# A change to a kernel

A Trainium2 kernel in raw Bass. Each change is traced through the code before it is run; then its result is given, and at the end why.

## The inputs

From the reference program:

~~~python
D_MODEL = 2048
BATCH = 1
SEQ = 256
DEPTH = 2
DEC_BATCH = 8
DEC_SEQ = 1
PAST_LEN = 2048
PAGE_SIZE = 128
N_A_LAYERS = DEPTH // 2
N_B_LAYERS = DEPTH - N_A_LAYERS
SSM_GROUP = 16
SSM_GROUPS = D_MODEL // SSM_GROUP
SSM_STATE = 64
DT_MIN = 0.001
DT_MAX = 0.1
N_HEADS = 16
HEAD_DIM = D_MODEL // N_HEADS
N_KV_HEADS = 4
GQA_REP = N_HEADS // N_KV_HEADS
CMP_BLOCK = 32
CMP_STRIDE = 16
CMP_PARTS = CMP_BLOCK // CMP_STRIDE
CMP_HIDDEN = HEAD_DIM
SLC_BLOCK = 64
N_SELECT = 16
WINDOW = 512
WIN_QBLOCK = 128
SLC_QBLOCK = 32
ROPE_THETA = 10000.0
ATTN_SCALE = HEAD_DIM ** -0.5
D_FF = -(-8 * D_MODEL // (3 * 256)) * 256
PLE_DIM = 256
NORM_EPS = 1e-6
NEG_INF = -1e30
FORCED_SCORE = 1e9
kernel_name = 'yoco_s5_nsa_decode_step'
~~~

## The kernel

This version passes the check below. Parts that the changes do not touch are left out, as marked.

~~~python
from contextlib import ExitStack
import concourse.bass as bass
import numpy as np
from concourse import mybir
F32, F32R, I32 = mybir.dt.float32, mybir.dt.float32r, mybir.dt.int32
ALU, ACT, AX = mybir.AluOpType, mybir.ActivationFunctionType, mybir.AxisListType
ds = bass.ds
P = 128
D, TP, TS, DEPTH = 2048, 256, 8, 2
T = TP + TS
KC = D // P
FF = 5632
# ... lines 13 to 15 left out
GRP, ST = 16, 64
NQ = 64
# ... lines 18 to 23 left out
MAGIC = 12582912.0
# ... lines 25 to 31 left out
RING = 4
# ... lines 33 to 35 left out
SLOT = UK * UN
def shape_constants():
# ... lines 38 to 51 left out
    out["iota"] = np.tile(np.arange(16, dtype=f), (P, 1))
    par = (np.arange(P) // GRP) % 2
    cm = np.zeros((P, 2, 2), f)
    cm[np.arange(P), 0, par], cm[np.arange(P), 1, par] = 1, -1
# ... lines 56 to 72 left out
class Sbuf:
    def __init__(self, nc, base):
        self.nc, self.at = nc, base
    def __call__(self, name, shape, dtype=F32, at=None):
# ... lines 77 to 81 left out
        assert where + size <= 229344, (name, where + size)
        return self.nc.alloc_sbuf_tensor_at(name, list(shape), dtype, offset=where)
def trunk_kernel(nc, io, out):
    sem_of = {}
    stack = ExitStack()
    def sem(name):
        if name not in sem_of:
            sem_of[name] = stack.enter_context(nc.semaphore(name))
        return sem_of[name]
    sb = Sbuf(nc, 16512)
# ... lines 92 to 98 left out
    WH = sb("w_head", [P, RING, SLOT], F32R)
    wl_at = sb.at
    WL = sb("w_rest", [P, RING, SLOT], F32R)
# ... lines 102 to 118 left out
    ONES = sb("ones", [P, P])
    IDENT = sb("ident", [P, P])
    ROPET = sb("ropet", [P, 2, T])
    EPSB = sb("eps_bias", [P, 8])
    PT = sb("page_table", [1, P], I32)
    region = sb.at
    NMIX, NFFN, NPLE, NKV_GAIN, NFIN = (0, 1), (2, 3), (4, 5), 6, 7
    ROWS_H, ROWS_L, rl_at = [None, None], [None, None], None
    NROW = P + 2
    ROWS_H[0] = sb("rows_head0", [P, TAPS // 2, 2, NROW], F32R)
    rl_at = sb.at
    ROWS_L[1] = sb("rows_rest1", [P, TAPS // 2, 2, NROW], F32R)
    ROWS_H[1] = sb("rows_head1", [P, TAPS // 2, 2, NROW], F32R)
    ROWS_L[0] = sb("rows_rest0", [P, TAPS // 2, 2, NROW], F32R, at=xl_at)
    W2K = sb("w2k", [P, 2, P])
    FIN = sb("ssm_last", [P, 2, NQ, 1 + TS])
    tail_at = sb.at
    W2V = sb("w2v", [P, P])
    GEL = sb("cmp_hidden", [P, 2 * P])
    CMPO = sb("cmp_out", [P, 2 * P])
    ROPC = sb("ropec", [P, 2, P])
# ... lines 140 to 145 stand in the diff
    BCT = sb("bc_t", [P, 2, 4, P])
    CMASK = sb("cmask", [P, 2, 2])
    IOTA = sb("iota16", [P, 16])
    gb_at = sb.at
    GB = sb("turned", [P, 2, 2, TP])
    M12 = sb("prod_pool", [P, 2, 2, TP])
    HNC = sb("normed_chunk", [P, 2, T])
    RTMP = sb("rope_tmp", [P, 2 * P], at=rt_at)
    ARGA = sb("turns_hi", [P, NQ, 16], at=ph_at)
    ARGB = sb("turns_lo", [P, NQ, 16], at=pl_at)
    XRI = sb("state_ri", [P, 2, 2, 2, T], at=hn_at)
    TAB = sb("sines", [P, 2, 2, 2, TP], at=zb_at)
    YF = sb("y_full", [P, KC, T], at=xh_at)
    TAPS_NEXT = sb("taps_next", [P, 2, SLOT], at=xh_at + 8 * T * 4)
    OUTS = sb("states_out", [NQ, 2 * (1 + TS), P], at=tail_at)
    XN = sb("x_nat", [P, 2, D], at=region)
    PN = sb("p_nat", [P, DEPTH, 2, PLE], at=region)
    PS_ = sb("p_nat_s", [TS, DEPTH, PLE], at=region + 4096)
    XS = sb("x_nat_s", [TS, D], at=rl_at)
    VEC = sb("vec_nat", [P, 2, P], at=rl_at + 8192)
    AN = sb("a_nat", [NQ, 3, P], at=rl_at + 9216)
    LD = sb("logdt_nat", [NQ, 2], at=rl_at + 10752)
    S0 = sb("s0_nat", [P, 2, 4, P], at=rl_at + 10784)
    TAPS_FIRST = sb("taps_first", [P, RING, SLOT], at=xh_at)
# ... lines 170 to 175 stand in the diff
    KVT = sb("kv_t", [P, 6, G, T], at=region)
    QT = sb("q_t", [P, NH, T], at=region + 6 * 4 * T * 4)
    sb.at = att_at
    VNAT = sb("v_rows", [P, 2, 2, G * DH])
    KCP = sb("k_cmp_p", [P, 64])
# ... lines 181 to 195 left out
    sb.at = scratch
# ... lines 197 to 200 left out
    RTW = sb("new_scores", [P, 2, TS * G])
# ... lines 202 to 214 left out
    at = sb.at
    sb.at = 16512 + KC * T * 4
# ... lines 217 to 219 left out
    BD = sb("own_head", [P, TS * G])
# ... lines 221 to 230 left out
    assert sb.at <= xl_at + KC * T * 4
    YN = sb("y_rows", [P, 2, D], at=region)
    YS = sb("y_rows_s", [TS, D], at=region + 2 * D * 4)
    sb.at = at
    PSUM = stack.enter_context(nc.psum_tensor("psum", [P, 8, 512], F32))
# ... lines 236 to 276 left out
    raw_ready = [sem(f"raw_ready{k}") for k in range(RING)]
    units_used, head_done, rest_done = sem("units_used"), sem("head_done"), sem("rest_done")
    free_a, free_b = sem("free_a"), sem("free_b")
    x_done, sq_done, ssq_done = sem("x_done"), sem("sq_done"), sem("ssq_done")
    norm_sum, rt_done, rstd_done = sem("norm_sum"), sem("rt_done"), sem("rstd_done")
    hn_done, xh_done, xl_done = sem("hn_done"), sem("xh_done"), sem("xl_done")
    glu_sig, prod_done, hh_done, hl_done = (sem(n) for n in ("glu_sig", "prod_done", "hh_done", "hl_done"))
# ... lines 284 to 291 stand in the diff
    cmp_tp, cmp_head, cmp_rest, cmp_part, cmp_gelu, cmp_mm2, cmp_out, cmp_kept, rope_part = (
        sem(n) for n in ("cmp_tp", "cmp_head", "cmp_rest", "cmp_part", "cmp_gelu", "cmp_mm2", "cmp_out", "cmp_kept", "rope_part"))
    pool_t1, dve_ks, pool_fs, act_abs, act_tab = (sem(n) for n in ("pool_t1", "dve_ks", "pool_fs", "act_abs", "act_tab"))
    hn_chunk, pe_bu, pe_xs_first, pe_xs, act_x, pool_rot, dve_n, dve_g, dve_scan, pool_der, dve_n2, dve_h, pool_hs, pe_y, pool_fin = (
        sem(n) for n in ("hn_chunk", "pe_bu", "pe_xs_first", "pe_xs", "act_x", "pool_rot", "dve_n", "dve_g", "dve_scan", "pool_der", "dve_n2", "dve_h", "pool_hs", "pe_y", "pool_fin"))
    shift_stored = sem("shift_stored")
    y_sum, y_gelu, b_prod, arg_ready, stored = (sem(n) for n in ("y_sum", "y_gelu", "b_prod", "arg_ready", "stored"))
    def load_unit(sp, u, src, first=False):
        if not (u.known and u.n < RING) and not first:
            sp.wait_ge(rest_done, u.n - (RING - 1))
        sp.dma_start(RAW[:, u.slot, :].rearrange("p (k n) -> p k n", k=src.shape[1]), src).then_inc(raw_ready[u.slot], 16)
    def split_head(act, u):
        act.wait_ge(raw_ready[u.slot], 16 * u.turn)
        if not (u.known and u.n < TAP_UNITS + RING):
            act.wait_ge(units_used, u.n - (RING - 1) - TAP_UNITS)
        nc.scalar.activation(WH[:, u.slot, :], RAW[:, u.slot, :], ACT.Copy).then_inc(head_done, 1)
    def split_rest(dve, u):
        dve.wait_ge(head_done, u.n + 1)
        nc.vector.tensor_tensor(WL[:, u.slot, :], RAW[:, u.slot, :], WH[:, u.slot, :].bitcast(F32),
                                ALU.subtract).then_inc(rest_done, 1)
    def group_matmuls(pe, ph, i, c0, kunits, bank, heads, rests, ready):
        for ku in range(kunits):
            u = Unit(ph.base, ph.per, i, c0 + ku)
            pe.wait_ge(rest_done, u.n + 1)
            for kk in range(UK):
# ... lines 317 to 319 left out
                for n in range(4):
                    w = slice(kk * UN + n * P, kk * UN + (n + 1) * P)
                    o = PSUM[:, bank + n, 0:T]
                    nc.tensor.matmul(o, WH[:, u.slot, w], heads[:, k, :], start=k == 0, stop=False)
                    nc.tensor.matmul(o, WH[:, u.slot, w], rests[:, k, :], start=False, stop=False)
                    last = nc.tensor.matmul(o, WL[:, u.slot, w], heads[:, k, :], start=False,
                                            stop=k == UK * kunits - 1)
            last.then_inc(units_used, 1)
    NORMS = {"mix0": 0, "ffn0": 1, "ple0": 2, "kv": 3, "ffn1": 4, "ple1": 5, "fin": 6}
# ... lines 329 to 331 left out
    def norm_bank(name):
        return PSUM[:, SUM_BANK if name == "mix0" else 0, 0:T]
    def rms_pe(pe, name):
        k = NORMS[name]
        pe.wait_ge(free_a, by_name[NEXT_PHASE[name]].groups if name in NEXT_PHASE else ngr)
        for j in range(4):
            pe.wait_ge(ssq_done, 4 * (k - 1) + j + 1)
            last = nc.tensor.matmul(norm_bank(name), ONES[:, :], SSQ[:, j, :], start=j == 0, stop=j == 3)
        last.then_inc(norm_sum, 1)
    def rms_act(act, name):
        k = NORMS[name]
        nc.scalar.activation(EPSB[:, 3:4], EPSB[:, 0:1], ACT.Sqrt)
        act.wait_ge(norm_sum, k + 1)
        nc.scalar.activation(RT[:, :], norm_bank(name), ACT.Sqrt, scale=1.0 / D, bias=EPSB[:, 0:1]).then_inc(rt_done, 1)
    def rms_dve(dve, name):
        k = NORMS[name]
        dve.wait_ge(rt_done, k + 1)
        nc.vector.reciprocal(RSTD[:, :], RT[:, :]).then_inc(rstd_done, 1)
        dve.wait_ge(rstd_done, k + 1)
    def norm_act(act, name, used=None):
# ... lines 352 to 354 left out
        for c in range(KC):
            act.wait_ge(hn_done, n + c + 1)
            nc.scalar.activation(XH[:, c, :], HN[:, c % 4, :], ACT.Copy).then_inc(xh_done, 1)
    def norm_dve(dve, name, gain):
        m = XLS.get(name)
        def rest(c):
            dve.wait_ge(xh_done, m + c + 1)
            nc.vector.tensor_tensor(XL[:, c, :], HN[:, c % 4, :], XH[:, c, :].bitcast(F32),
                                    ALU.subtract).then_inc(xl_done, 1)
# ... lines 364 to 373 left out
    def square_act(act, k, chunks, done, count):
        act.wait_ge(done, count)
# ... lines 376 to 380 left out
    def weight(name, i, half):
        def cols(w, at, rows=None):
# ... lines 383 to 385 left out
        if name == "glu":
            return cols(io["ssm_w_glu"][0], i * UN + half * D)
# ... lines 388 to 418 left out
        def body(i, wait=True):
# ... lines 420 to 456 left out
    def start_sp(sp):
        sp.dma_start(IDENT[:, :], io["k_ident"]).then_inc(ld["const"], 16)
        for k, name in enumerate(("ssm_a_re", "ssm_a_im")):
            sp.dma_start(AN[:, k, :], io[name][0].rearrange("(q e) p -> q (e p)", e=2)).then_inc(ld["ssm"], 16)
        sp.dma_start(LD[:, :], io["ssm_log_dt"][0].rearrange("(q e) -> q e", e=2)).then_inc(ld["ssm"], 16)
        sp.dma_start(PT[:, :], io["page_table"].rearrange("(o b) n -> o (b n)", o=1)).then_inc(ld["pt"], 16)
        sp.dma_start(IOTA[:, :], io["k_iota"]).then_inc(ld["iota"], 16)
        for k, name in enumerate(("state_ssm_re", "state_ssm_im")):
            sp.dma_start(S0[:, k, :, :], io[name][0].rearrange("(k b) (q e) p -> (b q) k (e p)", b=2, e=2)).then_inc(ld["s0"], 16)
        sp.wait_ge(ld["pt"], 16)
    def start_pool_loads(pool):
        def rows(x, n):
            return x.rearrange("(c p) -> c p", p=P) if n == 1 else x.rearrange("l (c p) -> (l c) p", p=P)
        for name, at in (("norm_mix_g", 0), ("norm_ffn_g", 32), ("norm_ple_g", 64)):
            pool.dma_start(VEC[at:at + 32, 0, :], rows(io[name], 2)).then_inc(ld["vec"], 16)
        for name, at in (("norm_kv_g", 96), ("norm_final_g", 112)):
            pool.dma_start(VEC[at:at + 16, 0, :], rows(io[name], 1)).then_inc(ld["vec"], 16)
        for name, at, n in (("ssm_d", 0, 16), ("ssm_b_glu", 16, 32)):
            pool.dma_start(VEC[at:at + n, 1, :], rows(io[name], 2)).then_inc(ld["vec"], 16)
        for name, at in (("cmp_k_b1", 48), ("cmp_v_b1", 49)):
            pool.dma_start(VEC[at:at + 1, 1, :], io[name].rearrange("(a p) -> a p", a=1)).then_inc(ld["vec"], 16)
        pool.dma_start(CMASK[:, :, :], io["k_cmask"]).then_inc(ld["late"], 16)
        pool.dma_start(W2K[:, 0, :], io["cmp_k_w2"]).then_inc(ld["late"], 16)
        pool.dma_start(W2K[:, 1, 0:64], io["cmp_k_w2"][:, 64:128]).then_inc(ld["late"], 16)
        pool.dma_start(W2K[:, 1, 64:128], io["cmp_k_w2"][:, 0:64]).then_inc(ld["late"], 16)
        pool.dma_start(W2V[:, :], io["cmp_v_w2"]).then_inc(ld["late"], 16)
        pool.dma_start(ROPC[:, :, :], io["k_ropec"]).then_inc(ld["late"], 16)
        pool.dma_start(ROPET[:, :, :], io["k_ropet"]).then_inc(ld["late"], 16)
    SUM_BANK = 3
    def x_bank(c):
        return 4 + c % 3
    def start_pe(pe):
        def turn(bank, ins):
            for src, at in ins:
# ... lines 491 to 493 left out
        def x_job(c):
            if c % 4 == 0:
                pe.wait_ge(ld_x[c // 4], 32 if c == 0 else 16)
            if c >= 3:
                if c - 3 < X_BY_DVE:
                    pe.wait_ge(x_evac_dve, c - 2)
                else:
# ... lines 501 to 534 stand in the diff
        nc.vector.memset(EPSB[:, 1:2], -HALFPI).then_inc(ones_done, 1)
        nc.vector.memset(CMPO[:, :], 0.0)
        dve.wait_ge(ld["ssm"], L_SSM)
        nc.vector.tensor_copy(AN[:, 2, :].rearrange("q (e p) -> q e p", e=2),
                              LD[:, :].unsqueeze(2).to_broadcast([NQ, 2, ST])).then_inc(par_dve, 1)
        dve.wait_ge(tp_done, 1)
        nc.vector.tensor_copy(PR[:, 0:3, :], PSUM[:, 7, 0:3 * NQ].rearrange("p (k q) -> p k q", k=3)).then_inc(tp_evac, 1)
        for c in range(X_BY_DVE):
# ... lines 543 to 561 stand in the diff
            act.dma_start(XN[:, :, sl], io["x_prompt"][0].rearrange("(q p) d -> p q d", p=P)[:, :, sl]).then_inc(ld_x[q], 16)
            if q == 0:
                act.dma_start(XS[:, :], io["x_sample"].rearrange("b o d -> (b o) d")).then_inc(ld_x[0], 16)
        for u in range(RING):
            act.dma_start(TAPS_FIRST[:, u, :].rearrange("p (t h) -> p t h", h=P),
                          w1[0][8 * u:8 * u + 8].rearrange("t d h -> d t h")).then_inc(raw_ready[u], 16)
# ... lines 568 to 578 stand in the diff
        act.wait_ge(x_evac_dve, X_BY_DVE)
# ... lines 580 to 604 stand in the diff
        par_steps[0] += 1
        ins.then_inc(arg_ready, 1)
        dve.wait_ge(arg_ready, par_steps[0])
    def tt_par(dve, o, a, b, op):
        link_par(dve, nc.vector.tensor_tensor(o, a, b, op))
    def rounded_par(dve, o, a, tmp):
        link_par(dve, nc.vector.tensor_scalar(tmp, a, MAGIC, -MAGIC, ALU.add, ALU.add))
        tt_par(dve, o, a, tmp, ALU.subtract)
    def small(k):
        return PSF[:, k, :]
    def par(k):
        return PR[:, k, :]
    def turns_step_dve(dve):
        V, s, r = nc.vector, small, par
        dve.wait_ge(par_act, 1)
        V.tensor_tensor(s(0), r(3), r(0), ALU.mult).then_inc(par_dve, 1)
        tt_par(dve, s(1), r(3), r(1), ALU.mult)
        link_par(dve, V.tensor_scalar(s(2), s(1), INV2PI, MAGIC, ALU.mult, ALU.add))
        link_par(dve, V.tensor_scalar(s(2), s(2), -MAGIC, None, ALU.add))
        link_par(dve, V.scalar_tensor_tensor(out=s(3), in0=s(2), scalar=-TWOPI_A, in1=s(1), op0=ALU.mult, op1=ALU.add))
        link_par(dve, V.scalar_tensor_tensor(out=s(3), in0=s(2), scalar=-TWOPI_B, in1=s(3), op0=ALU.mult, op1=ALU.add))
        link_par(dve, V.tensor_scalar(s(4), s(3), INV2PI, None, ALU.mult))
        link_par(dve, V.tensor_scalar(s(4), s(4), 0.5, -0.5, ALU.min, ALU.max))
        link_par(dve, V.tensor_scalar(s(6), s(4), 0.25, None, ALU.add))
        link_par(dve, V.tensor_scalar(s(7), s(6), MAGIC, -MAGIC, ALU.add, ALU.add))
# ... lines 630 to 646 stand in the diff
            tt_par(dve, o, a, b, op)
        dve.wait_ge(par_act, 4)
        tt(r(7), r(4), r(6), ALU.mult)
        tt(r(8), r(4), r(5), ALU.mult)
        link_par(dve, V.tensor_scalar(s(1), r(7), -1.0, None, ALU.add))
        tt(s(2), r(0), r(0), ALU.mult)
        tt(s(3), r(1), r(1), ALU.mult)
        tt(s(2), s(2), s(3), ALU.add)
        link_par(dve, V.reciprocal(s(2), s(2)))
        tt(s(3), s(1), r(0), ALU.mult)
        tt(s(6), r(8), r(1), ALU.mult)
        tt(s(3), s(3), s(6), ALU.add)
        tt(r(9), s(3), s(2), ALU.mult)
        tt(s(3), r(8), r(0), ALU.mult)
# ... lines 661 to 666 stand in the diff
        tt(tmp[0], re, h_re, ALU.mult)
        tt(tmp[1], im, h_im, ALU.mult)
        tt(tmp[2], re, h_im, ALU.mult)
        tt(tmp[3], im, h_re, ALU.mult)
# ... lines 671 to 677 stand in the diff
    def carried_at(p, t, h):
        at = 2 * P + TS * (2 * t + h)
        return mm_bank(p + LEAD if p < NPAIR - 1 else NITEM - 1), slice(at, at + TS)
    def mm_bank(k):
        return 2 if k % 2 == 0 else 7
# ... lines 683 to 688 left out
        at = 32 * (2 * (p % 2) + t)
        return slice(at, at + 32)
    def head_rows(k, u, g):
        return ROWS_H[k % 2][:, :, g, 32 * u:32 * u + 32].rearrange("p s (q n) -> p s q n", n=8)
    def rest_rows(k, u, g):
        return ROWS_L[k % 2][:, :, g, 32 * u:32 * u + 32].rearrange("p s (q n) -> p s q n", n=8)
# ... lines 695 to 710 left out
    def load_next_taps(sp, at):
        for u in range(at, at + 2):
            if u >= 2:
                sp.wait_ge(rest_done, RING + u - 1)
            sp.dma_start(TAPS_NEXT[:, u % 2, :].rearrange("p (t h) -> p t h", h=P),
                         w1[1][8 * u:8 * u + 8].rearrange("t d h -> d t h")).then_inc(raw_ready[u], 16)
# ... lines 717 to 725 left out
    def stage1_sp(sp):
# ... lines 727 to 737 left out
        sp.dma_start(PN[:, :, :, :], io["p_prompt"].rearrange("l o (q p) d -> p l (o q) d", p=P)).then_inc(ld["p"], 16)
        sp.dma_start(PS_[:, :, :], io["p_sample"].rearrange("l b o d -> b l (o d)")).then_inc(ld["p"], 16)
    def turn_pages_pe(pe, k, lo, hi):
        if k >= NITEM:
            return
        for m in range(lo, hi):
            u, g, n = m // 2, m % 2, 8 * k + m
            if g == 0:
                pe.wait_ge(page_ready[u], 64 * (k + 1))
            if n >= 2:
                pe.wait_ge(cmp_rest, n - 1)
            for q in range(4):
                last = nc.tensor.transpose(PSUM[:, n % 2, q * P:(q + 1) * P], RAW[:, u, 256 * q + g * DH:256 * q + (g + 1) * DH], IDENT[:, :])
            last.then_inc(cmp_tp, 1)
    def taps_pe(pe, k, part):
# ... lines 753 to 760 left out
        if k % (2 * NKV) == 0:
            pe.wait_ge(rest_done, RING * (k // (2 * NKV)) + part + 1)
        o = PSUM[:, mm_bank(k), 0:2 * P]
        for t in range(8 * part, 8 * part + 8):
            w = slice(t % 8 * P, (t % 8 + 1) * P)
            sh = t // 16
            hi, lo = (r[k % 2][:, t % 16, :, sh:sh + P] for r in (ROWS_H, ROWS_L))
            nc.tensor.matmul(o, WH[:, part, w], hi, start=t == 0, stop=False)
            nc.tensor.matmul(o, WH[:, part, w], lo, start=False, stop=False)
            last = nc.tensor.matmul(o, WL[:, part, w], hi, start=False, stop=t == TAPS - 1)
        last.then_inc(cmp_part, 1)
    def second_pe(pe, k):
        if not 0 <= k < NITEM:
            return
        bank, at = second_at(k)
        pe.wait_ge(cmp_gelu, k + 1)
        if bank == SECOND_BANK:
            if k >= 1:
                pe.wait_ge(cmp_out, k)
            else:
                pe.wait_ge(ld["late"], L_LATE)
# ... lines 782 to 791 left out
    def turn_bc_pe(pe, c):
# ... lines 793 to 795 left out
        done = 2 * c - 1 + LEAD - 1
        if done >= 1:
            pe.wait_ge(cmp_out, done)
# ... lines 799 to 822 left out
    def carried_pe(pe, p, t, done):
# ... lines 824 to 831 left out
        last.then_inc(done, 1)
# ... lines 833 to 843 left out
                last = nc.tensor.matmul(PSUM[r, Y_BANK, 0:T], BCT[:, c % 2, 2 + h, r], XRI[:, p % 2, t, h, :], start=h == 0, stop=h == 1)
        last.then_inc(pe_y, 1)
    def stage1_pe(pe):
        for k in range(NITEM):
            p = k - LEAD
# ... lines 849 to 854 stand in the diff
            taps_pe(pe, k, 2)
            turn_pages_pe(pe, k + 1, 4, 6)
            if k == NITEM - 1:
                turn_embeds_pe(pe, DEPTH, 2 * DEPTH)
                second_pe(pe, k - 1)
# ... lines 860 to 862 left out
            turn_pages_pe(pe, k + 1, 6, 8)
# ... lines 864 to 870 left out
    def turn_embeds_pe(pe, lo, hi):
        pe.wait_ge(ld["p"], 32)
# ... lines 873 to 880 left out
    def heads_act(act, k, lo, hi):
        if k >= NITEM:
            return
        for m in range(lo, hi):
            n = 8 * k + m
            act.wait_ge(cmp_tp, n + 1)
            if m == 0 and k >= 2:
                act.wait_ge(cmp_part, 4 * (k - 1))
            nc.scalar.activation(head_rows(k, m // 2, m % 2), page_rows(n), ACT.Copy).then_inc(cmp_head, 1)
    def take_x_act(act, p):
# ... lines 891 to 896 left out
        nc.scalar.activation(XRI[:, p % 2, :, :, 0:TP], PSUM[:, BU_BANK:BU_BANK + 2, :].rearrange("p t (h n) -> p t h n", h=2), ACT.Copy)
        act.wait_ge(pe_xs, p + 1)
        bank, at = carried_at(p, 0, 0)
        nc.scalar.activation(XRI[:, p % 2, :, :, TP:T], PSUM[:, bank, at.start:at.start + 4 * TS].rearrange("p (t h n) -> p t h n", t=2, h=2),
                             ACT.Copy).then_inc(act_x, 1)
# ... lines 902 to 923 left out
    def keep_act(act, k):
# ... lines 925 to 930 left out
        else:
# ... lines 932 to 934 left out
            nc.scalar.activation(CMPO[0:NCMP, :], PSUM[0:NCMP, bank, at:at + 2 * P], ACT.Copy).then_inc(cmp_out, 1)
# ... lines 936 to 943 left out
    def take_bc_act(act, c):
# ... lines 945 to 949 left out
        nc.scalar.activation(BCT[:, c % 2, :, :], PSUM[:, SECOND_BANK, :].rearrange("p (k n) -> p k n", k=4), ACT.Copy).then_inc(bct_done, 1)
    def split_taps_act(act, u):
        act.wait_ge(raw_ready[u], 32)
        act.wait_ge(cmp_part, 4 * (2 * NKV - 1) + u + 1)
        nc.scalar.activation(WH[:, u, :], TAPS_NEXT[:, u % 2, :], ACT.Copy).then_inc(head_done, 1)
    def split_taps_dve(dve, u):
        dve.wait_ge(head_done, RING + u + 1)
        nc.vector.tensor_tensor(WL[:, u, :], TAPS_NEXT[:, u % 2, :], WH[:, u, :].bitcast(F32), ALU.subtract).then_inc(rest_done, 1)
# ... lines 958 to 960 left out
    def y_head_act(act, c):
        nc.scalar.activation(XL[:, c, :], YF[:, c, :], ACT.Copy).then_inc(xh_done, 1)
    def y_rest_dve(dve, c):
        dve.wait_ge(xh_done, c + 1)
        nc.vector.tensor_tensor(XH[:, c, :], YF[:, c, :], XL[:, c, :].bitcast(F32), ALU.subtract).then_inc(xl_done, 1)
    def stage1_act(act):
        for k in range(NITEM):
            p = k - LEAD
            boundary, final = k == 2 * NKV - 1, k == NITEM - 1
            heads_act(act, k + 1, 0, 2)
            keep_act(act, k - 2)
            if final:
                act.wait_ge(cmp_part, 4 * (NITEM - 1))
                act.wait_ge(y_gelu, KC - 2)
                for c in range(6):
                    y_head_act(act, c)
                first_units_act(act, 0)
# ... lines 978 to 983 stand in the diff
            if final:
                heads_embeds_act(act, 0, DEPTH)
                for c in range(6, 12):
                    y_head_act(act, c)
                first_units_act(act, 1)
            heads_act(act, k + 1, 4, 6)
# ... lines 990 to 999 left out
            heads_act(act, k + 1, 6, 8)
# ... lines 1001 to 1014 left out
    def heads_embeds_act(act, lo, hi):
        act.wait_ge(pool_t1, NPAIR)
        for j in range(lo, hi):
            n = 8 * NITEM + j
            act.wait_ge(cmp_tp, n + 1)
            nc.scalar.activation(PH[:, j // 2, j % 2, :], PSUM[:, n % 2, 0:T], ACT.Copy).then_inc(cmp_head, 1)
    def rests_dve(dve, k, lo, hi):
        if k >= NITEM:
            return
        for m in range(lo, hi):
            n = 8 * k + m
            dve.wait_ge(cmp_head, n + 1)
            nc.vector.tensor_tensor(rest_rows(k, m // 2, m % 2), page_rows(n), head_rows(k, m // 2, m % 2).bitcast(F32), ALU.subtract).then_inc(cmp_rest, 1)
    def rests_embeds_dve(dve, lo, hi):
        for j in range(lo, hi):
            n = 8 * NITEM + j
            dve.wait_ge(cmp_head, n + 1)
            nc.vector.tensor_tensor(PL[:, j // 2, j % 2, :], PSUM[:, n % 2, 0:T], PH[:, j // 2, j % 2, :].bitcast(F32), ALU.subtract).then_inc(cmp_rest, 1)
    def rotate_dve(dve, k):
# ... lines 1034 to 1036 left out
        sin, cos = (ROPC[:, j, :].unsqueeze(1).to_broadcast([P, 2, P]) for j in (1, 0))
# ... lines 1038 to 1045 left out
    def round_dve(dve, p):
# ... lines 1047 to 1049 left out
        nc.vector.tensor_scalar(TAB[:, p % 2, :, 1, :], TAB[:, p % 2, :, 0, :], MAGIC, -MAGIC, ALU.add, ALU.add).then_inc(dve_ks, 1)
    def sines(p, k):
        return TAB[:, p % 2, :, k, :].unsqueeze(2).to_broadcast([P, 2, 2, TP])
# ... lines 1053 to 1062 left out
    def joined_in_dve(dve, p):
# ... lines 1064 to 1067 left out
        nc.vector.tensor_tensor(GB[:, :, 0, :], M12[:, :, 1, :], GB[:, :, 0, :], ALU.subtract)
        nc.vector.tensor_tensor(GB[:, :, 1, :], M12[:, :, 0, :], GB[:, :, 1, :], ALU.add).then_inc(dve_g, 1)
    def scans_dve(dve, p):
# ... lines 1071 to 1073 left out
        for t in range(2):
            m = PR[:, 4, 2 * p + t:2 * p + t + 1].to_broadcast([P, TP])
# ... lines 1076 to 1084 left out
    def joined_out_dve(dve, p):
# ... lines 1086 to 1090 left out
        nc.vector.tensor_tensor(x[:, :, 0, :], M12[:, :, 1, :], x[:, :, 0, :], ALU.subtract)
# ... lines 1092 to 1106 left out
    def stage1_dve(dve):
        for k in range(NITEM):
            p = k - LEAD
            boundary, final = k == 2 * NKV - 1, k == NITEM - 1
            rotated_in_dve(dve, p)
            rotate_dve(dve, k - 2)
            if p >= 2 and p % 2 == 0:
                y_sum_dve(dve, p // 2 - 1)
            joined_in_dve(dve, p)
# ... lines 1116 to 1128 stand in the diff
            if final:
                rests_embeds_dve(dve, 0, DEPTH)
                for c in range(6, 12):
                    y_rest_dve(dve, c)
                first_units_dve(dve, 1)
            if p >= -1 and p % 2 == 1:
                chunk_dve(dve, p // 2 + 1)
            rests_dve(dve, k + 1, 4, 6)
# ... lines 1137 to 1144 left out
            rests_dve(dve, k + 1, 6, 8)
# ... lines 1146 to 1153 left out
    def turns_pool(pool, p):
# ... lines 1155 to 1160 left out
        a = ARGA[:, 2 * p:2 * p + 2, :].unsqueeze(3).to_broadcast(shape)
        b = ARGB[:, 2 * p:2 * p + 2, :].unsqueeze(2).to_broadcast(shape)
        nc.gpsimd.tensor_tensor(TAB[:, p % 2, :, 0, :].rearrange("p t (a b) -> p t a b", b=16), a, b, ALU.add).then_inc(pool_t1, 1)
    def parts_pool(pool, p):
# ... lines 1165 to 1169 left out
        nc.gpsimd.tensor_tensor(f, f, TAB[:, p % 2, :, 1, :], ALU.subtract).then_inc(pool_fs, 1)
    def last_states_pool(pool, p):
# ... lines 1172 to 1174 left out
        pool.wait_ge(pool_hs, p + 1)
        nc.gpsimd.tensor_tensor(FIN[:, :, 2 * p:2 * p + 2, :].rearrange("p k t b -> p t k b"), XRI[:, p % 2, :, :, TP - 1:T],
                                ONES[:, 0:4 * (1 + TS)].rearrange("p (t k b) -> p t k b", t=2, k=2), ALU.mult).then_inc(pool_fin, 1)
    def pad_bc_pool(pool, c):
        if c >= KC:
# ... lines 1180 to 1185 stand in the diff
        for k in range(2):
            Q.tensor_tensor(CPAD[:, k, :].rearrange("p (e s) -> p e s", e=2), CN_[:, k, :].unsqueeze(1).to_broadcast([P, 2, ST]),
                            CMASK[:, k, :].unsqueeze(2).to_broadcast([P, 2, ST]), ALU.mult)
        Q.tensor_tensor(BP[:, 0, :, :], cf[0], BN[:, 0, :, :], ALU.mult)
        Q.tensor_tensor(BP[:, 1, :, :], cf[1], BN[:, 1, :, :], ALU.mult)
        Q.tensor_tensor(BP[:, 2, :, :], cf[0], BN[:, 1, :, :], ALU.mult)
        Q.tensor_tensor(BP[:, 3, :, :], cf[1], BN[:, 0, :, :], ALU.mult).then_inc(b_prod, 1)
        pool.wait_ge(b_prod, c + 1)
        bp = BPAD[:, :, :].rearrange("p k (j e h) -> p k e j h", j=4, e=2)
        for e in range(2):
            r = slice(ST * e, ST * e + ST)
            Q.tensor_tensor(bp[r, 0, e], BP[r, 0], BP[r, 1], ALU.subtract)
            last = Q.tensor_tensor(bp[r, 1, e], BP[r, 2], BP[r, 3], ALU.add)
# ... lines 1199 to 1203 left out
        pool.wait_ge(act_x, p + 1)
        pool.wait_ge(act_tab, p + 1)
        if p >= 1:
            pool.wait_ge(dve_h, p)
        nc.gpsimd.tensor_tensor(M12[:, :, :, :], states_in(p), sines(p, 0), ALU.mult).then_inc(pool_rot, 1)
# ... lines 1209 to 1214 stand in the diff
        if not 0 <= p < NPAIR:
            return
# ... lines 1217 to 1223 stand in the diff
            p = k - LEAD
            rotated_in_pool(pool, p)
            carried_pool(pool, p)
            turns_pool(pool, p + 1)
            if p % 2 == 1:
# ... lines 1229 to 1234 left out
    HID_USES, at = {}, 1
# ... lines 1236 to 1286 left out
    def glu_dve(dve):
        ph = by_name["glu"]
        def bias(i, half):
            return GW[:, ds(4 * i + (16 + 16 * half), 4)].unsqueeze(2).to_broadcast([P, 4, T])
# ... lines 1291 to 1319 left out
    def gate_act(act, name, func, hidden):
# ... lines 1321 to 1324 left out
        def b(i):
            if hidden:
                act.wait_ge(free_b, ph.groups + i + 1)
                nc.scalar.activation(HH[:, ds(4 * i, 4), :], ZB[:, :, :], ACT.Copy).then_inc(hh_done, 1)
# ... lines 1329 to 1342 left out
    def hidden_pool(pool, name):
        ph = by_name[name]
        with pool.Fori(0, ph.steps) as i:
            pool.wait_ge(hh_done, HID_USES[name] + i)
            pool.wait_ge(free_b, ph.groups + i + 1)
            nc.gpsimd.tensor_tensor(HL[:, ds(4 * i, 4), :], ZB[:, :, :], HH[:, ds(4 * i, 4), :].bitcast(F32),
                                    ALU.subtract).then_inc(hl_done, 1)
# ... lines 1350 to 1367 left out
    def keep_groups_act(act, name, dst):
        def part(half, bank, free):
            return lambda i: nc.scalar.activation(dst(2 * i + half), bank, ACT.Copy).then_inc(free, 1)
        after_units(act, name, split_head, part(0, A4, free_a), part(1, B4, free_b))
    def keep_queries_act(act):
        def part(half, bank, free):
            def f(i):
                nc.scalar.activation(QT[:, 4 * (2 * i + half):4 * (2 * i + half) + 4, :], bank, ACT.Copy).then_inc(free, 1)
                if i == 0 and half == 0:
                    act.wait_ge(ld_gate, 32)
                    act.wait_ge(wg_zero, 1)
                    nc.scalar.activation(WGH[:, :, 0:48], WGR[:, :, :], ACT.Copy).then_inc(wg_head, 1)
            return f
        after_units(act, "q", split_head, part(0, A4, free_a), part(1, B4, free_b))
    def prepare_dve(dve):
# ... lines 1383 to 1386 left out
        def b(i):
            if i == 0:
                dve.wait_ge(wg_head, 1)
                V.tensor_tensor(WGL[:, :, 0:48], WGR[:, :, :], WGH[:, :, 0:48].bitcast(F32), ALU.subtract).then_inc(wg_split, 1)
# ... lines 1391 to 1406 left out
    def ffn_act(act, l):
        rms_act(act, f"ffn{l}")
# ... lines 1409 to 1412 left out
        rms_act(act, f"ple{l}")
        norm_act(act, f"ple{l}")
        gate_act(act, f"ple{l}", ACT.Sigmoid, False)
    def ffn_dve(dve, l):
        rms_dve(dve, f"ffn{l}")
# ... lines 1418 to 1421 left out
        rms_dve(dve, f"ple{l}")
# ... lines 1423 to 1427 left out
    class Steps:
        def __init__(self, name, steps):
            self.sem, self.steps, self.made = sem(name), steps, 0
        def made_by(self, ins, step):
            assert self.steps[self.made] == step, (step, self.steps[self.made])
            self.made += 1
            ins.then_inc(self.sem, 1)
        def wait(self, eng, step):
            eng.wait_ge(self.sem, self.steps.index(step) + 1)
    fs_tp, fs_used = sem("fs_tp"), sem("fs_used")
# ... lines 1438 to 1440 left out
    def states_pe(pe, lo, hi):
# ... lines 1442 to 1445 left out
        for j in range(lo, hi):
            if j >= 4:
                pe.wait_ge(fs_used, j - 3)
            for m in range(4 * j, min(4 * j + 4, n)):
                k, b = divmod(m, 1 + TS)
                last = nc.tensor.transpose(PSUM[0:NQ, fs_bank(j), (m % 4) * P:(m % 4 + 1) * P], FIN[:, k, :, b], IDENT[:, :])
            last.then_inc(fs_tp, 1)
    def states_dve(dve, lo, hi):
        for j in range(lo, hi):
            m = min(4, 2 * (1 + TS) - 4 * j)
            dve.wait_ge(fs_tp, j + 1)
            V.tensor_copy(OUTS[:, 4 * j:4 * j + m, :], PSUM[0:NQ, fs_bank(j), 0:m * P].rearrange("q (b s) -> q b s", s=P)).then_inc(fs_used, 1)
# ... lines 1458 to 1475 left out
    att_ready = [sem(f"att_ready{k}") for k in range(RING)]
    att_used = sem("att_used")
    ld_gate, ld_masks, ld_taps, ld_kc, ld_vc, gates_moved = (
        sem(n) for n in ("ld_gate", "ld_masks", "ld_taps", "ld_kc", "ld_vc", "gates_moved"))
    rows_stored = sem("rows_stored")
# ... lines 1481 to 1521 left out
    at_const, wg_zero, wg_head, wg_split, gates_done, gate_sig = (
        sem(n) for n in ("at_const", "wg_zero", "wg_head", "wg_split", "gates_done", "gate_sig"))
    raw_done, turned_done, part_done = sem("raw_done"), sem("turned_done"), sem("part_done")
    sw_done, sw_used, rope_cos, rope_done, new_done = (sem(n) for n in ("sw_done", "sw_used", "rope_cos", "rope_done", "new_done"))
    nt_done, nt_used, nat_stored = sem("nt_done"), sem("nt_used"), sem("nat_stored")
# ... lines 1527 to 1576 left out
    def rope_dve(dve, j):
        dst = ROPED[j]
        cos, sin = (ROPET[:, k, 0:TP].unsqueeze(1).to_broadcast([P, 4, TP]) for k in range(2))
# ... lines 1580 to 1674 left out
    def prompt_values_act(act):
        pc_pe.wait(act, "v second")
        pc_act.made_by(nc.scalar.activation(VCP[0:NCMPP, :, :].rearrange("p g d -> p (g d)"), PSUM[0:NCMPP, SIDE[1], :], ACT.Copy), "v rows")
# ... lines 1678 to 1685 left out
    sc_done, sc_used, mx_done, nm_done, ex_done, vis_done, rs_done, rc_done, fg_done, pr_done = (
        sem("ap_" + n) for n in ("scores", "scores_used", "max", "negmax", "exp", "visible", "sum", "recip", "factor", "probs"))
    pt_done, pt_taken, pv_done, po_used = (sem("ap_" + n) for n in ("t_done", "t_taken", "pv", "out_used"))
# ... lines 1689 to 1732 left out
    def prompt_mask_dve(dve, k):
# ... lines 1734 to 1742 left out
        V.tensor_tensor(s, score_view(k), mask.unsqueeze(1).to_broadcast([P, HREP, n]), ALU.add).then_inc(sc_used, 1)
# ... lines 1744 to 1747 left out
    def prompt_probs_dve(dve, k):
# ... lines 1749 to 1751 left out
        at = 16 * (k % 2)
        dve.wait_ge(ex_done, 4 * k + 4)
        if br == 0:
            vis = CMPV[:, 2 + qt, :].unsqueeze(1).to_broadcast([P, HREP, n])
# ... lines 1756 to 1766 left out
        V.tensor_tensor(s, s, SM[:, at + 12:at + 16].unsqueeze(2).to_broadcast([P, HREP, n]), ALU.mult).then_inc(pr_done, 1)
# ... lines 1768 to 1780 left out
    def prompt_take_act(act, k):
# ... lines 1782 to 1786 left out
        nc.scalar.activation(PTP[0:w, k % 2, 0:m, :], PSUM[0:w, PROBS_BANK:PROBS_BANK + m, :], ACT.Copy).then_inc(pt_taken, 1)
    kt_taken = [sem(f"kt_taken{k}") for k in range(2)]
    ks_done, q_ready, sc_taken = sem("ks_done"), sem("q_ready"), sem("sc_taken")
    vo_taken = [sem(f"vo_taken{k}") for k in range(2)]
    sp_pe = Steps("sp_pe", ["cmp scores", "new scores", "cmp turned", "block scores", "block sums", "cmp gated turned",
# ... lines 1792 to 1795 left out
    sp_dve = Steps("sp_dve", ["cmp negmax", "new taken", "cmp probs", "sums taken", "cmp gated", "win negmax", "win probs",
                              "win kept", "slc negmax", "slc probs", "new probs", "new kept", "new added",
                              "slc kept 1", "slc kept 3", "out"])
    ch_dve = sem("ch_dve")
# ... lines 1800 to 1802 left out
    CMP_BANK, NEW_BANK, ACC_BANK = SIDE[0], SIDE[1], SIDE[0]
    def link_dve(dve, ins):
        chain[0] += 1
        ins.then_inc(ch_dve, 1)
# ... lines 1807 to 1831 left out
    def take_keys(eng, u, e):
# ... lines 1833 to 1838 left out
        else:
            nc.scalar.activation(KT[:, k, :], PSUM[:, k, :], ACT.Copy).then_inc(kt_taken[1], 1)
# ... lines 1841 to 1868 left out
    def beside_keys_pe(pe, u):
# ... lines 1870 to 1879 left out
        if u == 5:
            sp_act.wait(pe, "block scores kept")
            sp_pe.made_by(nc.tensor.matmul(PSUM[:, CMP_BANK, 288:318], SAME[:, :], DM[:, 32:62], start=True, stop=True), "block sums")
# ... lines 1883 to 2006 left out
    def attention_act(act):
# ... lines 2008 to 2021 left out
        A(VO[:, 1, :], PSUM[:, ACC_BANK + 1, :], ACT.Copy).then_inc(vo_taken[1], 1)
# ... lines 2023 to 2045 left out
    def beside_keys_dve(dve, u):
        one = DM[:, 32:62].unsqueeze(2).to_broadcast([P, 30, 30])
        other = DM[:, 32:62].unsqueeze(1).to_broadcast([P, 30, 30])
        link = lambda ins: link_dve(dve, ins)
# ... lines 2050 to 2056 left out
        if u == 6:
            sp_pe.wait(dve, "block sums")
            sp_dve.made_by(V.tensor_copy(DM[:, 32:62], PSUM[:, CMP_BANK, 288:318]), "sums taken")
            sp_dve.wait(dve, "sums taken")
# ... lines 2061 to 2098 left out
    def beside_values_dve(dve, v):
        k, stage = divmod(v, 3)
        link = lambda ins: link_dve(dve, ins)
# ... lines 2102 to 2130 left out
    def attention_dve(dve):
        link = lambda ins: link_dve(dve, ins)
# ... lines 2133 to 2139 left out
        for k in range(2):
            ins = V.tensor_tensor(RTW[:, k, :], PSUM[:, NEW_BANK, 32 * k:32 * k + 32], BD[:, :], ALU.mult)
# ... lines 2142 to 2194 left out
    def out_heads_act(act):
# ... lines 2196 to 2199 left out
        for c in range(KC):
            if c in (4, 8):
                split_head(act, Unit(ph.base, ph.per, 0, 1 + c // 4))
            nc.scalar.activation(XH[:, c, :], QT[:, c, :], ACT.Copy).then_inc(xh_done, 1)
    def out_rests_dve(dve):
# ... lines 2205 to 2208 left out
        for c in range(KC):
# ... lines 2210 to 2212 left out
            V.tensor_tensor(XL[:, c, :], QT[:, c, :], XH[:, c, :].bitcast(F32), ALU.subtract).then_inc(xl_done, 1)
    fin_tp, fin_used = sem("fin_tp"), sem("fin_used")
# ... lines 2215 to 2356 left out
~~~

## The check

Each version is built for the chip and then run in the instruction-level simulator with its race detector on. The run must end, and the outputs must be finite and agree with the reference within bounds. A version can fail by a data race, a semaphore race, a deadlock, NaN or inf, wrong values, a read of memory that it has not written, or a refusal by the build. The simulator fills memory that was never written with NaN and refuses most reads of bytes that still belong to an earlier tile.

## Change 1, to the kernel above

~~~diff
--- before.py
+++ after.py
@@ -140,6 +140,7 @@
     PR = sb("ssm_par", [P, 11, NQ])
     BN = sb("b_raw", [P, 2, 4, GRP])
     CN_ = sb("c_raw", [P, 2, ST])
+    bp_at = sb.at
     BP = sb("b_prod", [P, 4, 4, GRP])
     BPAD = sb("b_pad", [P, 2, P])
     CPAD = sb("c_pad", [P, 2, P])
@@ -170,6 +171,7 @@
     SQ = sb("squares", [P, KC, T], at=hn_at)
     PSF = sb("par_small", [P, 8, NQ], at=gb_at)
     PTMP = sb("par_tmp", [P, 2, NQ * 16], at=gb_at + 8 * NQ * 4)
+    POOLS = sb("par_pool", [P, 4, NQ], at=bp_at)
     HH = sb("hid_head", [P, FC1, T], F32R, at=region)
     HL = sb("hid_rest", [P, FC1, T], F32R, at=region + FC1 * T * 4)
     att_at = region + 6 * 4 * T * 4 + KC * T * 4
@@ -284,8 +286,8 @@
     tp_done, tp_evac = sem("tp_done"), sem("tp_evac")
     ld = {n: sem("ld_" + n) for n in ("const", "vec", "pt", "iota", "ssm", "s0", "p", "late")}
     ld_x = [sem(f"ld_x{k}") for k in range(4)]
-    x_turned, x_evac_dve, x_evac_act, sq_first, ones_done, rows_padded = (
-        sem(n) for n in ("x_turned", "x_evac_dve", "x_evac_act", "sq_first", "ones_done", "rows_padded"))
+    x_turned, x_evac_dve, x_evac_act, sq_first, ones_done, rows_padded, turns_ready = (
+        sem(n) for n in ("x_turned", "x_evac_dve", "x_evac_act", "sq_first", "ones_done", "rows_padded", "turns_ready"))
     par_act, par_dve = sem("par_act"), sem("par_dve")
     page_ready = [sem(f"page_ready{k}") for k in range(RING)]
     bc_loaded, bc_ready, bct_tp, bct_done = (sem(n) for n in ("bc_loaded", "bc_ready", "bct_tp", "bct_done"))
@@ -501,34 +503,34 @@
                     pe.wait_ge(x_evac_act, c - 2 - X_BY_DVE)
             sl = slice(c * P, (c + 1) * P)
             turn(x_bank(c), [(XN[:, 0, sl], 0), (XN[:, 1, sl], P), (XS[:, sl], 2 * P)]).then_inc(x_turned, 1)
-        def sums(g):
-            pe.wait_ge(sq_first, g + 1)
-            for c in range(4 * g, 4 * g + 4):
-                last = nc.tensor.matmul(PSUM[:, SUM_BANK, 0:T], ONES[:, :], SQ[:, c, :], start=c == 0, stop=c == KC - 1)
-            if g == 3:
-                last.then_inc(norm_sum, 1)
         pe.wait_ge(ld["const"], 16)
         pe.wait_ge(par_dve, 1)
         turn(7, [(AN[:, k, :], k * NQ) for k in range(3)]).then_inc(tp_done, 1)
         for c in range(X_BY_DVE):
             x_job(c)
+        turn_pages_pe(pe, 0, 0, 2)
         pe.wait_ge(ld["s0"], 32)
         for k in range(2):
             if k:
                 pe.wait_ge(tp_evac, 1)
             turn(2 + 5 * k, [(S0[:, k, m, :], m * P) for m in range(4)]).then_inc(tp_done, 1)
+        turn_pages_pe(pe, 0, 2, 4)
         for c in range(X_BY_DVE, KC):
             x_job(c)
-        pe.wait_ge(ones_done, 1)
-        for g in range(4):
-            sums(g)
-            turn_pages_pe(pe, 0, 2 * g, 2 * g + 2)
+        turn_pages_pe(pe, 0, 4, 8)
         pe.wait_ge(ld["vec"], L_VEC)
         pe.wait_ge(x_evac_act, KC - X_BY_DVE)
         turn(4, [(VEC[:, 0, :], 0)])
         turn(5, [(VEC[0:50, 1, :], 0)]).then_inc(tp_done, 1)
         pe.wait_ge(tp_evac, 3)
         pe.wait_ge(rows_padded, 2)
+    def square_sums_pe(pe):
+        pe.wait_ge(ones_done, 1)
+        for c in range(KC):
+            if c % 4 == 0:
+                pe.wait_ge(sq_first, c // 4 + 1)
+            last = nc.tensor.matmul(PSUM[:, SUM_BANK, 0:T], ONES[:, :], SQ[:, c, :], start=c == 0, stop=c == KC - 1)
+        last.then_inc(norm_sum, 1)
     def start_dve(dve):
         nc.vector.memset(ONES[:, :], 1.0)
         nc.vector.memset(EPSB[:, 0:1], EPS)
@@ -543,19 +545,24 @@
             dve.wait_ge(x_turned, c + 1)
             nc.vector.tensor_copy(X[:, c, :], PSUM[:, x_bank(c), 0:T]).then_inc(x_evac_dve, 1)
         turns_step_dve(dve)
+        first_rest_dve(dve, 0)
+        rests_dve(dve, 0, 0, 2)
         for k in range(2):
             dve.wait_ge(tp_done, k + 2)
             nc.vector.tensor_copy(FIN[:, k, :, 1:1 + TS].rearrange("p q b -> p b q"),
                                   PSUM[:, 2 + 5 * k, :].rearrange("p (b q) -> p b q", q=NQ)).then_inc(tp_evac, 1)
-        rests_dve(dve, 0, 0, 4)
-        turns_low_dve(dve)
+        first_rest_dve(dve, 1)
+        rests_dve(dve, 0, 2, 4)
+        first_rest_dve(dve, 2)
         rests_dve(dve, 0, 4, 6)
-        turns_high_dve(dve)
+        first_rest_dve(dve, 3)
         rests_dve(dve, 0, 6, 8)
         dve.wait_ge(tp_done, 4)
         nc.vector.tensor_copy(GV[:, :], PSUM[:, 4, 0:P])
         nc.vector.tensor_copy(GW[:, :], PSUM[:, 5, 0:50]).then_inc(tp_evac, 1)
-        rms_dve(dve, "mix0")
+    def first_rest_dve(dve, u):
+        dve.wait_ge(head_done, u + 1)
+        nc.vector.tensor_tensor(WL[:, u, :], TAPS_FIRST[:, u, :], WH[:, u, :].bitcast(F32), ALU.subtract).then_inc(rest_done, 1)
     def start_act(act):
         for q in range(4):
             sl = slice(q * 512, (q + 1) * 512)
@@ -568,11 +575,19 @@
             if u == 1:
                 act.wait_ge(tp_evac, 1)
                 nc.scalar.activation(PR[:, 3, :], PR[:, 2, :], ACT.Exp).then_inc(par_act, 1)
+        def first_head(u):
+            act.wait_ge(raw_ready[u], 16)
+            nc.scalar.activation(WH[:, u, :], TAPS_FIRST[:, u, :], ACT.Copy).then_inc(head_done, 1)
+            heads_act(act, 0, 2 * u, 2 * u + 2)
+        first_head(0)
         act.wait_ge(par_dve, 2)
         nc.scalar.activation(PR[:, 4, :], PSF[:, 0, :], ACT.Exp).then_inc(par_act, 1)
+        first_head(1)
         for c in range(X_BY_DVE, KC):
             act.wait_ge(x_turned, c + 1)
             nc.scalar.activation(X[:, c, :], PSUM[:, x_bank(c), 0:T], ACT.Copy).then_inc(x_evac_act, 1)
+        first_head(2)
+        first_head(3)
         act.wait_ge(par_dve, 3)
         nc.scalar.activation(PR[:, 5, :], PSF[:, 4, :], ACT.Sin, scale=TWOPI_IN).then_inc(par_act, 1)
         nc.scalar.activation(PR[:, 6, :], PSF[:, 5, :], ACT.Sin, scale=TWOPI_IN).then_inc(par_act, 1)
@@ -580,25 +595,17 @@
         act.wait_ge(x_evac_act, KC - X_BY_DVE)
         for g in range(4):
             nc.scalar.activation(SQ[:, 4 * g:4 * g + 4, :], X[:, 4 * g:4 * g + 4, :], ACT.Square).then_inc(sq_first, 1)
-        for u in range(RING):
-            act.wait_ge(raw_ready[u], 16)
-            nc.scalar.activation(WH[:, u, :], TAPS_FIRST[:, u, :], ACT.Copy).then_inc(head_done, 1)
-            heads_act(act, 0, 2 * u, 2 * u + 2)
-        rms_act(act, "mix0")
     def start_pool(pool):
         for r in (ROWS_L[0], ROWS_H[1]):
             nc.gpsimd.memset(r[:, :, :, P:NROW].bitcast(F32), 0.0)
         nc.gpsimd.memset(BPAD[:, :, :], 0.0).then_inc(rows_padded, 1)
         pool.wait_ge(rows_padded, 1)
-        for u in range(RING):
-            pool.wait_ge(head_done, u + 1)
-            nc.gpsimd.tensor_tensor(WL[:, u, :], TAPS_FIRST[:, u, :], WH[:, u, :].bitcast(F32), ALU.subtract).then_inc(rest_done, 1)
-            pool.wait_ge(rest_done, u + 1)
         pool.wait_ge(x_turned, KC)
         pool.wait_ge(tp_done, 4)
         nc.gpsimd.memset(ROWS_H[0][:, :, :, P:NROW].bitcast(F32), 0.0)
         nc.gpsimd.memset(ROWS_L[1][:, :, :, P:NROW].bitcast(F32), 0.0).then_inc(rows_padded, 1)
         pool.wait_ge(rows_padded, 2)
+        turns_parts_pool(pool)
     X_BY_DVE = 8
     par_steps = [0]
     def link_par(dve, ins):
@@ -630,17 +637,27 @@
         V.tensor_tensor(s(5), s(6), s(7), ALU.subtract).then_inc(par_dve, 1)
     def par_tmp(k):
         return PTMP[:, k, :].rearrange("p (q b) -> p q b", b=16)
-    def turns_low_dve(dve):
+    def turns_parts_pool(pool):
+        Q, done = nc.gpsimd, [0]
+        def link(ins):
+            done[0] += 1
+            ins.then_inc(turns_ready, 1)
+            pool.wait_ge(turns_ready, done[0])
         it = IOTA[:, :].unsqueeze(1).to_broadcast([P, NQ, 16])
-        dve.wait_ge(ld["iota"], 16)
-        tt_par(dve, par_tmp(0), small(4).unsqueeze(2).to_broadcast([P, NQ, 16]), it, ALU.mult)
-        rounded_par(dve, ARGB[:, :, :], par_tmp(0), par_tmp(1))
-    def turns_high_dve(dve):
-        it = IOTA[:, :].unsqueeze(1).to_broadcast([P, NQ, 16])
-        link_par(dve, nc.vector.tensor_scalar(small(6), small(4), 16.0, None, ALU.mult))
-        rounded_par(dve, small(1), small(6), small(7))
-        tt_par(dve, par_tmp(0), small(1).unsqueeze(2).to_broadcast([P, NQ, 16]), it, ALU.mult)
-        rounded_par(dve, ARGA[:, :, :], par_tmp(0), par_tmp(1))
+        wide = lambda a: a.unsqueeze(2).to_broadcast([P, NQ, 16])
+        def rounded(o, a, tmp):
+            link(Q.tensor_scalar(tmp, a, MAGIC, -MAGIC, ALU.add, ALU.add))
+            link(Q.tensor_tensor(o, a, tmp, ALU.subtract))
+        pool.wait_ge(par_dve, 3)
+        pool.wait_ge(ld["iota"], 16)
+        link(Q.tensor_tensor(par_tmp(0), wide(small(4)), it, ALU.mult))
+        rounded(ARGB[:, :, :], par_tmp(0), par_tmp(1))
+        link(Q.tensor_scalar(POOLS[:, 0, :], small(4), 16.0, None, ALU.mult))
+        rounded(POOLS[:, 1, :], POOLS[:, 0, :], POOLS[:, 2, :])
+        link(Q.tensor_tensor(par_tmp(0), wide(POOLS[:, 1, :]), it, ALU.mult))
+        rounded(ARGA[:, :, :], par_tmp(0), par_tmp(1))
+        assert done[0] == N_TURNS, done[0]
+    N_TURNS = 9
     def coefficients_dve(dve):
         V, s, r = nc.vector, small, par
         def tt(o, a, b, op):
@@ -661,6 +678,11 @@
         tt(s(6), s(1), r(1), ALU.mult)
         tt(s(3), s(3), s(6), ALU.subtract)
         tt(r(10), s(3), s(2), ALU.mult)
+    def carried_dve(dve):
+        r = par
+        def tt(o, a, b, op):
+            tt_par(dve, o, a, b, op)
+        dve.wait_ge(turns_ready, N_TURNS)
         re, im = (r(k).unsqueeze(2).to_broadcast([P, NQ, TS]) for k in (7, 8))
         tmp = [PTMP[:, k // 2, k % 2 * NQ * TS:(k % 2 + 1) * NQ * TS].rearrange("p (q b) -> p q b", b=TS) for k in range(4)]
         h_re, h_im = FIN[:, 0, :, 1:1 + TS], FIN[:, 1, :, 1:1 + TS]
@@ -671,7 +693,7 @@
         tt(h_re, tmp[0], tmp[1], ALU.subtract)
         tt(h_im, tmp[2], tmp[3], ALU.add)
         assert par_steps[0] == N_PAR, par_steps[0]
-    N_PAR = 39
+    N_PAR, N_COEF = 30, 24
     NPAIR, NITEM = NQ // 2, 4 * NKV
     LEAD = 1
     BU_BANK, Y_BANK, SECOND_BANK = 4, 6, 3
@@ -849,6 +871,8 @@
             taps_pe(pe, k, 0)
             turn_pages_pe(pe, k + 1, 0, 2)
             taps_pe(pe, k, 1)
+            if k == 0:
+                square_sums_pe(pe)
             turn_pages_pe(pe, k + 1, 2, 4)
             if k == NITEM - 1:
                 turn_embeds_pe(pe, 0, DEPTH)
@@ -978,6 +1002,8 @@
             heads_act(act, k + 1, 2, 4)
             if boundary:
                 split_taps_act(act, 0)
+            if k == 0:
+                rms_act(act, "mix0")
             tables_act(act, p + 1)
             if k % 2 == 0:
                 shift_act(act, *item(k)[0:2])
@@ -1116,13 +1142,17 @@
             rests_dve(dve, k + 1, 0, 2)
             if k == 0:
                 coefficients_dve(dve)
+                rests_dve(dve, k + 1, 2, 4)
+                carried_dve(dve)
+                rms_dve(dve, "mix0")
             round_dve(dve, p + 1)
             if final:
                 for c in range(6):
                     y_rest_dve(dve, c)
                 first_units_dve(dve, 0)
             scans_dve(dve, p)
-            rests_dve(dve, k + 1, 2, 4)
+            if k:
+                rests_dve(dve, k + 1, 2, 4)
             if boundary:
                 split_taps_dve(dve, 0)
             rotated_out_dve(dve, p)
@@ -1180,6 +1210,7 @@
             return
         Q = nc.gpsimd
         pool.wait_ge(bc_loaded, 64 * c + 64)
+        pool.wait_ge(arg_ready, N_COEF)
         cf = [PR[:, k, 4 * c:4 * c + 4].unsqueeze(2).to_broadcast([P, 4, GRP]) for k in (9, 10)]
         if c >= 1:
             pool.wait_ge(bct_tp, c)
@@ -1209,6 +1240,7 @@
     def carried_pool(pool, p):
         if not 0 <= p < NPAIR:
             return
+        pool.wait_ge(arg_ready, N_PAR)
         xs = XRI[:, p % 2, :, :, TP:T]
         nc.gpsimd.tensor_tensor(xs, FIN[:, :, 2 * p:2 * p + 2, 1:1 + TS].rearrange("p k t b -> p t k b"), xs, ALU.add).then_inc(pool_hs, 1)
     def rotated_out_pool(pool, p):
@@ -1217,7 +1249,6 @@
         pool.wait_ge(dve_scan, p + 1)
         nc.gpsimd.tensor_tensor(M12[:, :, :, :], GB[:, :, :, :], sines(p, 0), ALU.mult).then_inc(pool_der, 1)
     def stage1_pool(pool):
-        pool.wait_ge(arg_ready, N_PAR)
         pool.wait_ge(norm_sum, 1)
         pool.wait_ge(ld["late"], L_LATE)
         for k in range(LEAD - 1, NITEM + LEAD):
~~~

### Trace

1. The diff, hunk by hunk.
   - `bp_at`, `POOLS` [P,4,NQ] at `bp_at`: a new view over `BP`.
   - New semaphore `turns_ready`.
   - `start_pe`: page transposes of item 0 move between the x jobs. The square sums leave for `square_sums_pe` (bank 3, `norm_sum`).
   - `start_dve`: `first_rest_dve` writes WL (`rest_done`). The turns calls and `rms_dve` leave.
   - `start_act`: `first_head(u)` writes WH and calls `heads_act(act, 0, 2u, 2u+2)`; units 0 and 1 now precede the X evacuation.
   - `start_pool`: the WL work leaves and `turns_parts_pool` arrives.
   - The parameter chain is split into coefficients and `carried_dve`; `N_PAR, N_COEF = 30, 24`.
   - `stage1_pe/act/dve` at k=0: sums, `rms_*` and the carried step are inserted.
   - `pad_bc_pool` and `carried_pool` wait on `arg_ready`; the wait at the head of `stage1_pool` goes.

2. `POOLS` space. 4*64*4 = 1024 bytes, and `BP` is 4*4*16*4 = 1024 bytes, so it fits exactly. `BP` is written by `pad_bc_pool` on the same Pool engine, and every turns step is followed by `pool.wait_ge(turns_ready, done[0])`. Rows 0, 1 and 2 of `POOLS` are each written before they are read. Closed.

3. Chain counts. In `turns_step_dve`, s(1), s(2) twice, s(3) twice, s(4) twice, s(6) and s(7) make 9. In the coefficients, r7, r8, s1, three for the squares, the reciprocal, s3, s6, s3, r9, s3, s6, s3 and r10 make 15, so 24 = `N_COEF`. The carried step has four products and two combinations: 30 = `N_PAR`. On Pool: 1+2+1+2+1+2 = 9 = `N_TURNS`. All agree.

4. Does Pool's use of PTMP and small(4) collide with DVE's coefficients? DVE writes s(1), s(2), s(3) and s(6); Pool reads s(4) after `par_dve` 3 and keeps its own scalars in `POOLS`. `carried_dve` touches PTMP only after `dve.wait_ge(turns_ready, N_TURNS)`. Closed.

5. `rotated_in_pool(0)` writes M12, which lies under PTMP (gb_at+2048 to +10240, against M12 at +4096 to +8192), and it runs ahead of the `arg_ready` wait in `carried_pool`. It waits `act_tab` 1. The tables need rounded turns from `round_dve(0)`, which stands after `carried_dve` on DVE, whose last step waited for its own completion. The body of `tables_act` is left out; `act_x` 1 likewise rests on the normalised chunk, made later on DVE. No collision shows.

6. SQ at `hn_at` is now read during k=0. Pool still has `pool.wait_ge(norm_sum, 1)` before stage 1, and `rms_act` waits `norm_sum` too, so no printed writer overtakes the sums.

7. Deadlock check of the start.
   - PE does x jobs 0..7, then pages n=0,1 with no `cmp_rest` wait. Act's `first_head(0)` waits `raw_ready[0]` and `cmp_tp` 1, 2. DVE's `first_rest_dve(0)` waits `head_done` 1, and its rests wait `cmp_head` 1, 2.
   - PE pages n=2,3 wait `cmp_rest` 1, 2, which are met. Act's `first_head(1)` waits `cmp_tp` 3, 4, which come before x job 8.
   - x job 11 waits `x_evac_act` 1, after `first_head(1)`. Pages 4..7 wait `cmp_rest` 3..6, from DVE's later rests.
   - At k=0 Act's heads 2..4 of item 1 follow the sums on PE, `rms_act` follows them, and DVE takes rests 2..4 before `rms_dve`. No cycle.

8. What memory do the early heads write? `head_rows(k, u, g)` returns `ROWS_H[k % 2][:, :, g, 32 * u:32 * u + 32]`, so item 0 writes `ROWS_H[0]`. The layout has `region = sb.at`, then `ROWS_H[0] = sb("rows_head0", [P, TAPS // 2, 2, NROW], F32R)` with no `at`, so it starts at `region`. With 16 taps rows (`t % 16`) and NROW = 130 it takes 16*2*130*4 = 16640 bytes. `XN = sb("x_nat", [P, 2, D], at=region)` takes 2*2048*4 = 16384 bytes from the same start. The two overlap almost wholly.

9. Which bytes meet? Heads of u=0, g=0 write, for each s, bytes 1040*s to 1040*s+128. For s=4 that is 4160..4288. x job 8 transposes `XN[:, 0, 1024:1152]`, bytes 4096..4608, so 4160..4288 lies inside it. Job 9 (4608..5120) meets g=1 at s=4: 4160+520 = 4680..4808. In the second half of XN, s=12 gives 12480..12608, inside job 8's bytes 12288..12800.

10. Does anything order the heads after those reads? Before the change Act reached `heads_act(act, 0, ...)` only after `act.wait_ge(x_turned, c + 1)` up to c=15, so XN was dead. Now `first_head(0)` waits only `raw_ready[0]` 16 and `cmp_tp` 1 and 2. Those transposes stand on PE after x jobs 0..7 and before x jobs 8..15. The jobs 8, 9 and 10 wait `x_evac_dve` 6, 7 and 8, which DVE raises before its dependence on Act's heads. The later PE waits `cmp_rest` 1 and 2 do put heads n=0 and 1 before job 8, which makes that part an ordered overwrite: x is corrupted before it is read.

11. The second pair is not ordered even so. `first_head(1)` writes heads n=2,3 (u=1, words 32..64: for s=4, g=0 bytes 4288..4416, again inside job 8) after `cmp_tp` 3, 4. PE goes from those transposes straight to x job 8, whose wait is `x_evac_dve` 6. Act's write and PE's read of the same SBUF bytes have no edge between them. The Trainium skill, in its overview, calls unsynchronised concurrent access to one memory a real hazard.

12. The loads add another pair. XN columns 1024..2047 arrive by Act's DMAs on `ld_x[2]` and `ld_x[3]`. When `first_head(0)` runs, PE has waited only `ld_x[0]` and `ld_x[1]`, for c=0..7. Issuing those DMAs earlier on Act is not completion; the DMA page of the Trainium skill says that the completion semaphore is the ordering a kernel author has. The heads' write at 4160 covers bytes that the DMA writes there, so the order rests on Act's wait for `raw_ready[0]` 16, raised by a load that Act issued later on its queue.

13. Pool's pads of `ROWS_H[0]` keep `pool.wait_ge(x_turned, KC)`, which shows that the overlay requires XN to be finished. DVE's rests go to `ROWS_L[0]` at `xl_at`, away from XN.

14. Weighing. The overlay of `ROWS_H[0]` on XN is certain from the printed addresses, and no schedule orders heads 2,3 against x job 8. Wrong x values would also follow, but the race detector meets the unordered accesses first. The forecast is a data race in SBUF.

Verdict before the run: it fails with a data race (chance of passing: 4 in 100).

### Result

The version failed with a data race.

~~~text
RaceCondition: Single-core race (core 0)
WRITE(rows_head0_70) without proper synchronization with prior op READ(x_nat_100) which is PE instruction #52, but this WRITE is only synchronized with PE instructions through #47.
Prior Instruction I-9376 :  PE Matmult wait:S[x_evac_dve]>=6 out=[dt.float32@psum_set+3072:[[4096, 128], [1, 128]]] in=[dt.float32@ident_66_set:[[128, 128], [1, 128]], dt.float32@x_nat_100_set+1024:[[4096, 128], [1, 128]]] start_tensor_calc=True stop_tensor_calc=True is_transpose=True tile_size=(128, 128) tile_position=(0, 0) 
Current Instruction I-27833 : ACT Activation wait:S[cmp_tp]>=3 out=[dt.float32r@rows_head0_70_set+32:[[4160, 128], [260, 16], [1, 32]]] in=[dt.float32@psum_set:[[4096, 128], [8, 16], [128, 4], [1, 8]], 0, 1, 0] func=ActivationFunctionType.Copy  update:S[cmp_head]++1
~~~

## Trying a fix

Step 11 found it: heads n=2 (`cmp_tp` 3) write `rows_head0` unordered with job 8's read, `x_nat`+1024, `x_evac_dve` 6. Step 10 shares the cure: heads follow `x_turned` 16, pages 2, 3 follow x jobs. Bank 3's `RT` read likewise needs `rt_done` before Pool's stage.

~~~diff
--- before.py
+++ after.py
@@ -515,8 +515,7 @@
                 pe.wait_ge(tp_evac, 1)
             turn(2 + 5 * k, [(S0[:, k, m, :], m * P) for m in range(4)]).then_inc(tp_done, 1)
-        turn_pages_pe(pe, 0, 2, 4)
         for c in range(X_BY_DVE, KC):
             x_job(c)
-        turn_pages_pe(pe, 0, 4, 8)
+        turn_pages_pe(pe, 0, 2, 8)
         pe.wait_ge(ld["vec"], L_VEC)
         pe.wait_ge(x_evac_act, KC - X_BY_DVE)
@@ -579,5 +578,4 @@
             act.wait_ge(raw_ready[u], 16)
             nc.scalar.activation(WH[:, u, :], TAPS_FIRST[:, u, :], ACT.Copy).then_inc(head_done, 1)
-            heads_act(act, 0, 2 * u, 2 * u + 2)
         first_head(0)
         act.wait_ge(par_dve, 2)
@@ -587,6 +585,9 @@
             act.wait_ge(x_turned, c + 1)
             nc.scalar.activation(X[:, c, :], PSUM[:, x_bank(c), 0:T], ACT.Copy).then_inc(x_evac_act, 1)
+        heads_act(act, 0, 0, 4)
         first_head(2)
+        heads_act(act, 0, 4, 6)
         first_head(3)
+        heads_act(act, 0, 6, 8)
         act.wait_ge(par_dve, 3)
         nc.scalar.activation(PR[:, 5, :], PSF[:, 4, :], ACT.Sin, scale=TWOPI_IN).then_inc(par_act, 1)
@@ -1250,5 +1251,5 @@
         nc.gpsimd.tensor_tensor(M12[:, :, :, :], GB[:, :, :, :], sines(p, 0), ALU.mult).then_inc(pool_der, 1)
     def stage1_pool(pool):
-        pool.wait_ge(norm_sum, 1)
+        pool.wait_ge(rt_done, 1)
         pool.wait_ge(ld["late"], L_LATE)
         for k in range(LEAD - 1, NITEM + LEAD):
~~~

Act reaches the heads only after `x_turned` 16, so every `XN` read and load is finished. Pages 2 and 3 no longer hold x job 8 behind `cmp_rest`, so no cycle forms. `rt_done` 1 implies `norm_sum` 1, and Act needs nothing from Pool's stage before it. The remaining risk is a left-out consumer of `SQ` bytes, bank 3 or the parameter tiles at k=0; the printed counts are unchanged. Chance of passing: 77 in 100.

The patched version passed the check.

The patched version passes; it was not run on a chip. The heads' new place cures the race and gives up their overlap with x jobs 8 to 15, while the first two units' `WH` splits stay early. Moving `XN` away from `region` would also remove the overlap, but the printed lines do not show whether SBUF has room for it. "needs `rt_done`" guesses at the left-out waits of `turn_bc_pe`: no run reported bank 3, and that hunk, not tested alone, may only add order.

## Why change 1 failed

The deciding rule comes from the message: a write needs an edge from the prior read of the same bytes. Before the change, two orders protected `XN`: item 0's heads stood behind the `x_turned` waits of Act's evacuation loop, and the page transposes whose `cmp_tp` they wait for stood after all the x jobs on PE. The change moved the first four heads ahead of that loop's waits and their page transposes ahead of x job 8, so both orders were lost for them.

A chip would be harmed too (not run): heads 0 and 1 are ordered before job 8 and overwrite columns that jobs 8 and 9 read.

The trace in hindsight. Steps 8 to 11 decided it, and they hold: the shared start at `region`, the bytes inside job 8's slice, and no edge from that job to the second pair of heads. The recounts hold as well: 24, 30, 9, 16640 and 16384.

Step 12's pair, heads against the `ld_x[2]` load, is not named by the message. In the patched version the heads follow all x jobs, and those waited for the loads, so the ordered overwrite of step 10 is gone too.

Step 5 rested on the left-out body of `tables_act`. The patched version keeps the Pool turns and the split of the parameter chain and passes, which supports steps 2 to 5 in the simulator only. Step 6 is supported with Pool's wait on `norm_sum` replaced by the later `rt_done`. Step 7's order at the start was altered by the patch, so the pass does not test it as written.

To carry over. When a change moves a write earlier on its engine, list every buffer that shares bytes with the destination (here through `at=`) and check that the write is still ordered, by its own waits or through other engines, after the last read and the last load of the bytes that it overwrites. A wait that stays in the code, such as the one on `cmp_tp`, may cover less once the instruction that raises it has moved too.
